# A change to a kernel

A Trainium2 kernel in raw Bass. Each change is traced through the code before it is run; then its result is given, and at the end why.

## The inputs

From the reference program:

~~~python
D_MODEL = 1024
BATCH = 1
SEQ = 256
DEPTH = 2
CTX_LEN = 256
GRID_W = 64
N_MOD = 9
D_FF = 2816
EPS = 1e-6
A_HEADS = 4
A_HEAD_DIM = 128
A_WIDTH = A_HEADS * A_HEAD_DIM
MLSTM_CHUNK = 128
CONV_W = 3
B_GROUPS = 4
B_GROUP_DIM = 128
B_WIDTH = B_GROUPS * B_GROUP_DIM
SGU_CHUNK = 128
EVEN_IN = 4 * A_WIDTH + 4 * A_HEADS + 2 * B_WIDTH
EVEN_MIX = A_WIDTH + B_WIDTH
C_HEADS = 16
C_KV_HEADS = 4
C_GROUP = C_HEADS // C_KV_HEADS
C_HEAD_DIM = 64
WINDOW = 128
ATTN_BLOCK = 128
ODD_QKV = (C_HEADS + 2 * C_KV_HEADS) * C_HEAD_DIM
ROPE_BASE = 10000.0
N_EVEN = (DEPTH + 1) // 2
N_ODD = DEPTH // 2
f32 = jnp.float32
DEPTH_2 = 1
N_ATTN_HEADS = 16
QK_NOPE_DIM = 64
QK_ROPE_DIM = 32
V_HEAD_DIM = 64
Q_LORA_RANK = 384
KV_LORA_RANK = 256
ROPE_THETA = 10000.0
Q_BLOCK = 128
ATTN_SCALE = (QK_NOPE_DIM + QK_ROPE_DIM) ** -0.5
N_SSD_HEADS = 16
SSD_HEAD_DIM = 64
SSD_GROUPS = 2
HEADS_PER_GROUP = N_SSD_HEADS // SSD_GROUPS
SSD_STATE = 128
SSD_CONV = 5
SSD_CHUNK = 128
FFN_CONV = 3
def setup_inputs(seed=0):
    out = dict(first_inputs(seed))
    for name, value in second_inputs(seed + 1).items():
        if name != "x":
            out[name + "_2"] = value
    return out
def setup_inputs(seed=0):
    import zlib
    import numpy as np
    out = dict(_drawn_inputs(seed))
    spreads = {}
    factors = {'mlstm_norm': 8.0,
     'sgu_norm': 6.77,
     'sgu_b': 3.428,
     'attn_sink': 25.867,
     'q_norm_2': 8.0,
     'ssd_conv_b_2': 5.676,
     'ssd_d_2': 7.098,
     'ffn_conv_b_2': 8.0}
    for name, (base, spread) in spreads.items():
        noise = np.random.default_rng([zlib.crc32(name.encode()), seed]).standard_normal(out[name].shape)
        drawn = base * np.exp(spread * noise) if base else spread * noise
        out[name] = __import__('jax').numpy.asarray(drawn.astype(out[name].dtype))
    for name, factor in factors.items():
        out[name] = (out[name] * factor).astype(out[name].dtype)
    return out
~~~

## The kernel

This version passes the check below. Parts that the changes do not touch are left out, as marked.

~~~python
from contextlib import ExitStack
import numpy as np
import concourse.bass as bass
from concourse import mybir
ALU = mybir.AluOpType
ACT = mybir.ActivationFunctionType
AX = mybir.AxisListType
F32 = mybir.dt.float32
F32R = mybir.dt.float32r
P = 128
D = 1024
KD = D // P
SEQ = 256
TOK = 2 * SEQ
TT = TOK // P
# ... lines 16 to 18 left out
KF = F // P
N_MOD = 9
N_MOD_2 = 6
HEADS = 4
HEAD = 128
W_A = HEADS * HEAD
GROUPS_B = 4
W_B = GROUPS_B * P
# ... lines 27 to 29 left out
ROPE_BASE = 10000.0
GRID_W = 64
# ... lines 32 to 39 left out
S_HEADS = 16
S_DIM = 64
S_GROUPS = 2
S_STATE = 128
S_PER = S_HEADS // S_GROUPS
D_INNER = S_HEADS * S_DIM
# ... lines 46 to 81 left out
    col = (np.arange(SEQ) % GRID_W).astype(np.float32)
    n_freq = C_DIM // 4
    inv = np.float32(ROPE_BASE) ** (-np.arange(n_freq, dtype=np.float32) / np.float32(n_freq))
# ... lines 85 to 91 left out
    inv = np.float32(ROPE_BASE) ** (-np.arange(0, axis, 2, dtype=np.float32) / np.float32(axis))
# ... lines 93 to 102 left out
class Line:
    def __init__(self, semaphore):
        self.semaphore, self.count, self.steps, self.passed = semaphore, 0, [], {}
    def wait(self, *marks):
        for m in marks:
# ... lines 108 to 112 left out
            if self.passed.get(id(m.semaphore), 0) < m.value:
                self.passed[id(m.semaphore)] = m.value
                self.steps.append((None, m.semaphore, m.value))
    def do(self, emit, *after, counted=True):
        self.wait(*after)
        if counted:
            self.count += 1
            self.steps.append((emit, self.semaphore, 1))
        else:
            self.steps.append((emit, None, 0))
        return Mark(self.semaphore, self.count)
    def load(self, out, in_, semaphore, value, *after):
        self.wait(*after)
        self.steps.append((lambda e: e.dma_start(out, in_), semaphore, 16))
        return Mark(semaphore, value)
    def last(self):
        return Mark(self.semaphore, self.count)
# ... lines 130 to 137 left out
class Buffers:
    def __init__(self, buffers):
        self.free = [(b, ()) for b in buffers]
    def take(self):
        return self.free.pop(0)
    def give(self, buffer, *marks):
        self.free.append((buffer, marks))
class Chunk:
    pass
class Program:
    def __init__(self, nc, dram, mem, sems, order):
        self.nc, self.dram, self.mem, self.sems = nc, dram, mem, sems
# ... lines 150 to 155 stand in the diff
        self.chunks = {}
        self.raw_free = [None] * RAW_SLOTS
        self.split_free = [None] * SPLIT_SLOTS
# ... lines 159 to 163 left out
    def tt(self, out, a, b, op, *after, line=None):
        return (line or self.DVE).do(lambda e: e.tensor_tensor(out, a, b, op), *after)
    def copy(self, out, a, *after):
        return self.DVE.do(lambda e: e.tensor_copy(out, a), *after)
    def ts(self, out, a, s1, s2, op0, op1, *after):
        if op1 is None:
            return self.DVE.do(lambda e: e.tensor_scalar(out, a, s1, None, op0), *after)
        return self.DVE.do(lambda e: e.tensor_scalar(out, a, s1, s2, op0, op1), *after)
    def stt(self, out, a, s, b, op0, op1, *after):
        return self.DVE.do(lambda e: e.scalar_tensor_tensor(out=out, in0=a, scalar=s, in1=b, op0=op0, op1=op1),
                           *after)
    def act(self, out, in_, func, *after, **kw):
        return self.ACT.do(lambda e: e.activation(out, in_, func, **kw), *after)
    def mm(self, out, lhs, rhs, start, stop, *after, counted=False):
        return self.PE.do(lambda e: e.matmul(out, lhs, rhs, start=start, stop=stop, skip_group_check=True),
                          *after, counted=counted)
    def turn(self, out, in_, *after, counted=False):
        ident = self.mat("ident")[0:in_.shape[0], 0:in_.shape[0]]
# ... lines 182 to 186 left out
        return self.mm(out, wl, xh, False, stop, counted=counted)
# ... lines 188 to 190 left out
    def vec(self, name, i=0, n=1):
        at = VECTORS[name][0] + i
        return self.mem["vectors"][:, at:at + n]
    def mat(self, name):
        at = MATRICES.index(name) * P
        return self.mem["matrices"][:, at:at + P]
    def barrier(self):
        marks = [x.last() for x in (self.PE, self.ACT, self.DVE, self.POOL) if x.count]
        for x in (self.PE, self.ACT, self.DVE, self.POOL, self.SP):
            x.wait(*marks)
        return marks
    def load_ahead(self):
        while self.loaded < len(self.order):
            i = self.loaded
            name, at, width, _ = self.order[i]
# ... lines 206 to 213 left out
            c.landed = self.SP.load(raw, self.dram[name][at, :, 0:width], self.sems["raw"][slot],
# ... lines 215 to 218 left out
        name, at, width, parts = self.order[i]
# ... lines 220 to 228 left out
        c.ready = self.split(c.hi, c.lo, c.raw, c.landed, self.split_free[s])
        self.raw_free[slot] = c.ready
    def next_chunk(self, name, at, width, parts=True):
# ... lines 232 to 265 left out
    def side_step(self, n=1):
        for _ in range(n):
            if not self.side:
                return
            name, k, sec, q, pair, dest, bias, _ = self.side.pop(0)
            chunk = self.next_chunk(name, k + sec * 4 + q, CHUNK, parts=False)
            w = chunk.raw.rearrange("p (k n) -> p k n", k=KD)
            bank, free = self.banks.take()
            for kt in range(KD):
                g = kt % 4
                m = self.mm(bank[32 * g:32 * g + 32, 0:256], self.mem["silu_c"][:, pair, kt, :], w[:, kt, :],
                            kt < 4, kt >= 4, chunk.ready, free, self.silu_c_ready, counted=kt == KD - 1)
            self.done_with(chunk, m)
            row, row_free = self.temps.take()
            m = self.act(row[:, 0:256], bank[:, 0:256], ACT.Copy, m, row_free)
            self.banks.give(bank, m)
            self.end_side()
            self.side_open = (row, m, dest, bias, sec * KD + 2 * q)
    side_open = None
    def end_side(self):
        if self.side_open is None:
            return
        row, ready, dest, bias, at = self.side_open
        self.side_open = None
        bank, free = self.banks.take()
        for j in range(2):
            m = self.mm(bank[:, 2 * j:2 * j + 2], row[:, j * P:(j + 1) * P], self.mat("sum_groups")[:, 0:2],
                        True, True, ready, free, counted=j == 1)
        self.temps.give(row, m)
        m = self.tt(dest[:, at:at + 2, :], bank[:, 0:4].rearrange("p (j s) -> p j s", j=2),
                    self.vec(bias[0], bias[1] + at, 2).unsqueeze(2).broadcast_to((P, 2, 2)), ALU.add, m)
        self.banks.give(bank, m)
    def section(self, dest, sec, op, value):
        view = dest[:, sec * KD:(sec + 1) * KD, :]
        return self.ts(view, view, value, None, op, None, self.DVE.last())
    def finish_side(self):
# ... lines 302 to 361 stand in the diff
    def project(self, name, at, ktiles, cols, n, sources, ready, finish, first=True, last=True,
                banks=None, tokens=False, col0=0):
        chunk = self.next_chunk(name, at, ktiles * cols)
# ... lines 365 to 367 left out
        for t in range(cols // P):
            bank, free = self.banks.take() if banks is None else banks[t]
            for k in range(ktiles):
                c = slice(t * P, (t + 1) * P)
                xh, xl = sources(k)
                m = self.mm3(bank[:, 0:n], (hi[:, k, c], lo[:, k, c]), (xh, xl), first and k == 0,
                             last and k == ktiles - 1, chunk.ready, free, ready[k] if ready else None,
                             counted=k == ktiles - 1)
            out.append((bank, m))
        self.done_with(chunk, m)
        if last:
# ... lines 379 to 381 left out
    def project_group(self, specs, n, sources, ready):
        opened = []
        for name, at, cols, finish in specs:
            chunk = self.next_chunk(name, at, KD * cols)
            parts = [x.rearrange("p (k n) -> p k n", k=KD) for x in (chunk.hi, chunk.lo)]
# ... lines 387 to 397 left out
        for _, _, banks, finish in opened:
            for t, (bank, m) in enumerate(banks):
                finish(t, bank, m)
    def project_tokens(self, name, at, ktiles, cols, tiles, sources, ready, finish, view=None):
# ... lines 402 to 404 left out
        for pair in range(len(tiles) // 2):
            bank, free = self.banks.take()
            for j in range(2):
                tt = tiles[2 * pair + j]
                for k in range(ktiles):
                    xh, xl = sources(k, tt)
                    m = self.mm3(bank[:, j * cols:(j + 1) * cols], (xh, xl), (hi[:, k, :], lo[:, k, :]), k == 0,
                                 k == ktiles - 1, chunk.ready, free, ready[k] if ready else None,
                                 counted=k == ktiles - 1)
            if pair == len(tiles) // 2 - 1:
                self.done_with(chunk, m)
            finish(pair, bank, m)
    def n_parts(self, k, n=TOK):
        return self.mem["n_hi"][:, k, 0:n], self.mem["n_lo"][:, k, 0:n]
    def add_gated(self, bank, m, k, gate, n, final=True):
        h = self.mem["h"]
        for s in range(n // SEQ):
            at = slice(s * SEQ, (s + 1) * SEQ)
            e = self.stt(h[:, k, at], bank[:, at], gate(k, s), h[:, k, at], ALU.mult, ALU.add, m)
        self.banks.give(bank, e)
        self.h_ready[k] = e
# ... lines 426 to 432 stand in the diff
        t, free = self.temps.take()
        m = self.act(t[:, 0:n], g_bank[:, 0:n], ACT.Silu, g_mark, free)
        self.banks.give(g_bank, m)
        m = self.tt(t[:, 0:n], t[:, 0:n], u_bank[:, 0:n], ALU.mult, m, u_mark)
        self.banks.give(u_bank, m)
        return t, m
    def hidden(self, w_in, w_out, n, ready, gate, finish):
        a_hi, a_lo = self.mem["a_hi"], self.mem["a_lo"]
# ... lines 441 to 447 stand in the diff
        def gated(j, found):
            t, m = gate(j, n, *found[0], *found[1])
            slot = self.a_next % A_SLOTS
# ... lines 451 to 454 left out
        def outward(half):
            tiles = list(range(half * (KF // 2), (half + 1) * (KF // 2)))
            parts = [tiles[0:6], tiles[6:11]]
            for q in range(D // 256):
                banks = None
                for i, part in enumerate(parts):
                    at = w_out[1] + (half * (D // 256) + q) * 2 + i
                    banks = self.project(w_out[0], at, len(part), 256, n,
# ... lines 463 to 465 left out
                                         first=i == 0, last=i == 1,
                                         banks=None if banks is None else [(b, mk) for b, mk in banks])
            for j in tiles:
                self.a_free[placed[j][0]] = self.PE.last()
        half = KF // 2
        found = [{}, {}]
        self.side_step()
# ... lines 473 to 479 left out
        for j in range(half + 1, KF):
            inward(j)
        outward(1)
# ... lines 483 to 491 stand in the diff
        sb = mem["stage"][:, 4 * P:8 * P].rearrange("c (g p) -> c g p", g=GROUPS_B)
        src = lambda k: self.n_parts(k)
        src_t = lambda k, tt: (mem["n_hi"][:, k, tt * P:(tt + 1) * P], mem["n_lo"][:, k, tt * P:(tt + 1) * P])
        def conv(base, out):
            def finish(t, bank, m):
                tile = base + t
                x, free = self.temps.take()
                xv = x[:, :].rearrange("p (s t) -> p s t", s=2)
                bv = bank[:, :].rearrange("p (s t) -> p s t", s=2)
                w = lambda tap: self.vec("conv", tap * 8 + tile)
                m = self.act(x[:, :], bank[:, :], ACT.Copy, m, free, scale=w(1))
                m = self.stt(xv[:, :, 1:SEQ], bv[:, :, 0:SEQ - 1], w(0), xv[:, :, 1:SEQ], ALU.mult, ALU.add, m)
                m = self.stt(xv[:, :, 0:SEQ - 1], bv[:, :, 1:SEQ], w(2), xv[:, :, 0:SEQ - 1], ALU.mult, ALU.add, m)
                self.banks.give(bank, m)
                m = self.act(out[:, tile % 4, :], x[:, :], ACT.Silu, m)
                self.temps.give(x, m)
            return finish
# ... lines 509 to 521 left out
        small = mem["small"]
        gates = small[:, 0:TT * 16].rearrange("p (t g) -> p t g", t=TT)
        gate_marks = []
        def store_gates(pair, bank, m):
            e = self.tt(gates[:, 2 * pair:2 * pair + 2, :], bank[:, 0:32].rearrange("p (t g) -> p t g", t=2),
                        self.vec("gate_b", 0, 16).unsqueeze(1).broadcast_to((P, 2, 16)), ALU.add, m)
            self.banks.give(bank, e)
            gate_marks.append(e)
# ... lines 530 to 538 left out
                self.banks.give(bank, m)
            self.project_tokens("even_in", 10 + c, KD, 256, range(TT), src_t, ready, store_vb)
        ss = small[:, 64:64 + TT]
        for tt in range(TT):
# ... lines 543 to 549 stand in the diff
        n_read = self.PE.last()
        for g in range(GROUPS_B):
            bank, free = self.banks.take()
            for tt in range(TT):
                m = self.mm(bank[:, tt * P:(tt + 1) * P], vb[:, tt, g * P:(g + 1) * P], ws_t[:, g, :], True, True,
                            m2, tables, free, counted=tt == TT - 1)
            t, free = self.temps.take()
            m = self.stt(t[:, :].rearrange("p (t c) -> p t c", t=TT), bank[:, :].rearrange("p (t c) -> p t c", t=TT),
                         self.vec("sgu", g), sb[:, g, :].unsqueeze(1).broadcast_to((P, TT, P)), ALU.mult, ALU.add,
                         m, free)
            self.banks.give(bank, m)
            m = self.tt(t[:, :], t[:, :], u_t[:, g, :], ALU.mult, m, self.ACT.last())
            m = self.split(mem["n_hi"][:, 4 + g, :], mem["n_lo"][:, 4 + g, :], t[:, :], m, n_read)
            self.temps.give(t, m)
            b_done.append(m)
        self.barrier()
        gv = gates.rearrange("p t (d w h) -> p t d w h", d=2, w=2)
        lf = small[:, 96:96 + 8 * TT].rearrange("p (t d h) -> p t d h", t=TT, d=2)
        e1 = small[:, 128:128 + 8 * TT].rearrange("p (t d h) -> p t d h", t=TT, d=2)
        c_col = small[:, 160:160 + 8 * TT].rearrange("p (t d h) -> p t d h", t=TT, d=2)
        for tt in range(TT):
            m = self.log_one_plus_exp(lf[:, tt], e1[:, tt], gv[:, tt, :, 1, :], -1.0, gate_marks,
                                      small[:, 192:200].rearrange("p (d h) -> p d h", d=2))
        m = self.ts(lf, lf, -1.0, None, ALU.mult, None, m)
        bank, free = self.banks.take()
        bv = bank[:, 0:8 * TT].rearrange("p (t d h) -> p t d h", t=TT, d=2)
        for tt in range(TT):
            for d in range(2):
                tri = self.mat(("tri_f", "tri_b")[d])
                m2 = self.mm(bv[:, tt, d, :], tri, lf[:, tt, d, :], True, True, m, free, counted=True)
        m = self.tt(c_col, gv[:, :, :, 0, :], bv, ALU.subtract, m2)
        self.banks.give(bank, m)
# ... lines 582 to 592 stand in the diff
        for c in range(4):
            self.project("even_out", c, KD, 256, n, src, [m] * KD,
                         lambda t, bank, mk, c=c: self.add_gated(bank, mk, 2 * c + t, self.mod_scale(dest, 5), n))
        self.barrier()
    def log_one_plus_exp(self, out, e1, x, sign, after, tmp):
        m = self.ts(tmp, x, -1.0, None, ALU.mult, None, *after, self.DVE.last())
        m = self.tt(e1, tmp, x, ALU.min, m)
        m = self.act(e1, e1, ACT.Exp, m)
        m = self.ts(tmp, e1, 1.0, None, ALU.add, None, m)
        ln = self.act(out, tmp, ACT.Ln, m)
        m = self.stt(e1, tmp, 1.0, e1, ALU.subtract, ALU.subtract, m)
        r = self.DVE.do(lambda e: e.reciprocal(tmp, tmp), m, ln)
        m = self.tt(e1, e1, tmp, ALU.mult, r)
        m = self.tt(out, out, e1, ALU.subtract, m, ln)
        m = self.ts(tmp, x, sign, 0.0, ALU.mult, ALU.max, m)
        return self.tt(out, out, tmp, ALU.add, m)
    def mlstm(self, q_t, k_t, v, lf, c_col, m_cols):
        mem, small = self.mem, self.mem["small"]
        h_sum = mem["e_vb"]
        scale = HEAD ** -0.5
# ... lines 613 to 616 left out
        wide = lambda ap: ap.rearrange("p (h t) -> p h t", h=HEADS)
        ones = self.mat("ones")
# ... lines 619 to 622 left out
        for step in range(TT):
            for d in range(2):
# ... lines 625 to 630 left out
                for h in range(HEADS):
# ... lines 632 to 634 left out
                    mc = self.mm(c_bank[:, at], c_col[:, tt, d, h:h + 1].broadcast_to((P, P)), self.mat("ident"),
                                 True, True, c_free, m_cols, counted=h == HEADS - 1)
# ... lines 637 to 746 left out
        x, free = self.temps.take()
# ... lines 748 to 751 left out
        bank, free = self.banks.take()
# ... lines 753 to 759 left out
    def softmax(self, bank, m, scale, sink, out, out_free):
        slot = self.soft_n % 8
        self.soft_n += 1
        small, at = self.mem["small"], 8 * slot
        top, total = small[:, at:at + 1], small[:, at + 1:at + 2]
# ... lines 765 to 767 left out
        else:
            m = self.ts(top, top, -scale, sink[1], ALU.mult, ALU.min, m)
        p, free = self.temps.take()
        m = self.act(p[:, :], bank[:, :], ACT.Exp, m, free, scale=scale, bias=top, accum_out=total)
        self.banks.give(bank, m)
        if sink is not None:
            extra = small[:, at + 2:at + 3]
            m = self.act(extra, sink[0], ACT.Exp, m, bias=top)
            m = self.tt(total, total, extra, ALU.add, m)
        m = self.DVE.do(lambda e: e.reciprocal(total, total), m)
        m = self.ts(p[:, :], p[:, :], total, None, ALU.mult, None, m)
        self.soft_free[slot] = m
        t_bank, free = self.banks.take()
        for k in range(TT):
            m2 = self.turn(t_bank[:, k * P:(k + 1) * P], p[:, k * P:(k + 1) * P], m, free, counted=k == TT - 1)
        self.temps.give(p, m2)
        m = self.act(out, t_bank[:, :].rearrange("p (k q) -> p k q", k=TT), ACT.Copy, m2, out_free)
        self.banks.give(t_bank, m)
# ... lines 786 to 794 stand in the diff
        near = mem["stage"][:, 2 * SEQ:4 * SEQ].rearrange("q (b k) -> q b k", b=X_TILES)
        src_t = lambda k, tt: (mem["n_hi"][:, k, tt * P:(tt + 1) * P], mem["n_lo"][:, k, tt * P:(tt + 1) * P])
        swap = self.mat("swap")
        def store_k(t, bank, m):
            e = self.act(k_t[:, t, SEQ:TOK], bank[:, SEQ:TOK], ACT.Copy, m)
            self.rope(k_t[:, t, 0:SEQ], bank, e, P, cos, sin, swap, tables)
        self.project("odd_kv", 0, KD, 256, TOK, lambda k: self.n_parts(k), ready, store_k)
# ... lines 802 to 808 left out
        n_read = self.PE.last()
        neg = mem["small"][:, 128:144]
# ... lines 811 to 815 left out
        ready = [None] * KD
        for kv in range(C_KV):
            low = (kv % 2) * C_DIM
            rows = slice(low, low + C_DIM)
            for qb in range(X_TILES):
# ... lines 821 to 841 left out
                tiles = slice((kv // 2) * 4, (kv // 2) * 4 + 4)
                at = slice(qb * P, (qb + 1) * P)
                m = self.split(mem["n_hi"][rows, tiles, at], mem["n_lo"][rows, tiles, at],
                               t[rows, :].rearrange("p (j q) -> p j q", j=4), m, n_read)
                self.temps.give(t, m)
        for c in range(4):
            self.project("odd_out", c, KD, 256, SEQ, lambda k: self.n_parts(k, SEQ), [m] * KD,
                         lambda t, bank, mk, c=c: self.add_gated(bank, mk, 2 * c + t, self.mod_scale(dest, 5), SEQ))
        self.barrier()
    def second_mixer(self, dest):
        mem, small = self.mem, self.mem["small"]
# ... lines 853 to 861 stand in the diff
        src_x = lambda k: self.n_parts(k, SEQ)
        src_t = lambda k, tt: (mem["n_hi"][:, k, tt * P:(tt + 1) * P], mem["n_lo"][:, k, tt * P:(tt + 1) * P])
# ... lines 864 to 880 stand in the diff
            self.project("in_q", c, KD, (256, P)[c], SEQ, src_x, ready, lambda t, bank, m: found.append((bank, m)))
        m_cq = latent(found, SEQ, "q_norm", Q_RANK, cq)
        found = []
        self.project("in_kv", 0, KD, 256, TOK, src, ready, lambda t, bank, m: found.append((bank, m)))
        m_ckv = latent(found, TOK, "kv_norm", KV_RANK, ckv)
        def store_kr(t, bank, m):
# ... lines 887 to 890 left out
            self.m_kr = self.rope_from(kr[0:QD, 0:SEQ], x, e, QD, cos, sin, self.mat("turn"), tables)
        self.project("in_kr", 0, KD, P, TOK, src, ready, store_kr)
        def store_z(c):
            def finish(t, bank, m):
                self.banks.give(bank, self.act(z_t[:, 2 * c + t, :], bank[:, 0:SEQ], ACT.Silu, m))
            return finish
        for c in range(4):
            self.project("in_z", c, KD, 256, SEQ, src_x, ready, store_z(c))
        def conv(base, n):
            def finish(t, bank, m):
                tile = base + t
                s = n // SEQ
                x, free = self.temps.take()
                xv = x[:, 0:n].rearrange("p (s t) -> p s t", s=s)
                bv = bank[:, 0:n].rearrange("p (s t) -> p s t", s=s)
                w = lambda tap: self.vec("sconv_w", tap * 12 + tile)
                m = self.act(x[:, 0:n], bank[:, 0:n], ACT.Identity, m, free, scale=w(2),
                             bias=self.vec("sconv_b", tile))
                for tap in (0, 1, 3, 4):
                    off = tap - 2
                    o = slice(max(0, -off), SEQ - max(0, off))
                    i = slice(max(0, off), SEQ - max(0, -off))
                    m = self.stt(xv[:, :, o], bv[:, :, i], w(tap), xv[:, :, o], ALU.mult, ALU.add, m)
                self.banks.give(bank, m)
                out = xs_t[:, tile, 0:n] if tile < 8 else b_t[:, tile - 8, 0:n] if tile < 10 else c_t[:, tile - 10, :]
                m = self.act(out, x[:, 0:n], ACT.Silu, m)
                self.temps.give(x, m)
# ... lines 918 to 932 left out
        mix = mem["m_mix"]
        parts = lambda k: (mem["y_hi"][:, k, :], mem["y_lo"][:, k, :])
        for q in range(4):
            banks = None
            for i in range(2):
                banks = self.project("mix_out", 2 * q + i, KD, 256, SEQ, lambda k, i=i: parts(8 * i + k), None,
                                     lambda t, bank, m, q=q: self.banks.give(
                                         bank, self.act(mix[:, 2 * q + t, :], bank[:, 0:SEQ], ACT.Copy, m)),
                                     first=i == 0, last=i == 1, banks=banks)
        self.post_norm(mix, dest, 2, "mix_post")
    def post_norm(self, mix, dest, sec, weight, last=False):
# ... lines 944 to 960 stand in the diff
        xs, bt, y, state = mem["s_xs"], mem["s_b"], mem["s_y"], mem["s_state"]
        cb = mem["s_cb"]
        at = 64 + 32 * TT
        da = small[:, at:at + 32 * TT].rearrange("p (t g) -> p t g", t=TT)
        col = small[:, at + 128:at + 256].rearrange("p (t g) -> p t g", t=TT)
        e1 = small[:, at + 256:at + 288]
        tmp = small[:, at + 288:at + 320]
        neg_a = small[:, at + 320:at + 352]
        m = None
        for tt in range(TT):
            m = self.log_one_plus_exp(da[:, tt, :], e1, dt[:, tt, :], 1.0, [m], tmp)
        m = self.DVE.do(lambda e: e.tensor_copy(dt, da), m)
        m2 = self.act(neg_a, self.vec("a_log", 0, 32), ACT.Exp)
        m2 = self.ts(neg_a, neg_a, -1.0, None, ALU.mult, None, m2)
        m_da = self.tt(da, dt, neg_a.unsqueeze(1).broadcast_to((P, TT, 32)), ALU.mult, m, m2)
        bank, free = self.banks.take()
        for tt in range(TT):
            for d in range(2):
                g = slice(tt * 32 + d * 16, tt * 32 + d * 16 + 16)
                m = self.mm(bank[:, g], self.mat(("tri_f", "tri_b")[d]), da[:, tt, d * 16:d * 16 + 16], True, True,
                            m_da, free, counted=tt == TT - 1 and d == 1)
        m_col = self.ts(col, bank[:, 0:32 * TT].rearrange("p (t g) -> p t g", t=TT), -1.0, None, ALU.mult, None, m)
        self.banks.give(bank, m_col)
        for tt in range(TT):
            for half in range(2):
                bank, free = self.banks.take()
                for j in range(4):
                    m = self.turn(bank[:, j * P:(j + 1) * P], xs_t[:, 4 * half + j, tt * P:(tt + 1) * P], free,
                                  counted=j == 3)
# ... lines 990 to 996 left out
        bank, free = self.banks.take()
        for tt in range(X_TILES):
            for g in range(S_GROUPS):
                o = (tt * S_GROUPS + g) * P
                m = self.mm(bank[:, o:o + P], b_t[:, g, tt * P:(tt + 1) * P], c_t[:, g, tt * P:(tt + 1) * P], True,
                            True, free, counted=True)
# ... lines 1003 to 1006 left out
        wide = lambda ap: ap.rearrange("p (h l) -> p h l", h=4)
# ... lines 1008 to 1010 left out
        for d in range(2):
# ... lines 1012 to 1014 left out
            for step, tt in enumerate(order):
# ... lines 1016 to 1023 left out
                if tt < X_TILES:
                    cols = slice(tt * P, (tt + 1) * P)
                    for quad in range(4):
# ... lines 1027 to 1049 left out
                        for j in range(4):
# ... lines 1051 to 1054 left out
                            m = self.mm(out, state[:, h * S_DIM:(h + 1) * S_DIM], ce[:, j * P:(j + 1) * P], False,
                                        True, m_state, m3, counted=j == 3)
# ... lines 1057 to 1076 left out
                for g in range(S_GROUPS):
                    m = self.tt(heads(xd[g][:, :]), heads(xd[g][:, :]),
                                w[:, g * S_PER:(g + 1) * S_PER].unsqueeze(2).broadcast_to((P, S_PER, S_DIM)),
                                ALU.mult, m1, m_xd, self.PE.last())
                    bank, free = self.banks.take()
                    gc = slice(g * 512, (g + 1) * 512)
                    m4 = self.mm(bank[:, :], bt[:, tt, g * P:(g + 1) * P], xd[g][:, :], True, True, m, free,
                                 counted=True)
                    if step == 0:
                        m5 = self.copy(state[:, gc], bank[:, :], m4)
                    else:
                        sv = state[:, gc].rearrange("p (h e) -> p h e", h=S_PER)
                        m5 = self.tt(sv, sv, fade[:, g * S_PER:(g + 1) * S_PER].unsqueeze(2).broadcast_to(
                            (P, S_PER, S_DIM)), ALU.mult, m4, m2, self.DVE.last())
                        m5 = self.tt(state[:, gc], state[:, gc], bank[:, :], ALU.add, m5)
                    self.banks.give(bank, m5)
                    self.temps.give(xd[g], m4)
                m_state = m5
        for k in range(KD):
# ... lines 1096 to 1112 stand in the diff
        n = 0
        free_g = None
        for g in range(M_HEADS // HEADS_AT_ONCE):
# ... lines 1116 to 1119 left out
            for h in range(HEADS_AT_ONCE):
                bank, free = self.banks.take()
                for k in range(3):
                    m = self.mm3(bank[0:QD, 0:SEQ], (hi[:, k, h, :], lo[:, k, h, :]),
                                 (cq[0][:, k, :], cq[1][:, k, :]), k == 0, k == 2, chunk.ready, free, counted=k == 2)
# ... lines 1125 to 1142 left out
            for pair in range(2):
                bank, free = self.banks.take()
                for j in range(2):
                    tt = 2 * pair + j
                    c = slice(tt * P, (tt + 1) * P)
                    for k in range(2):
                        m = self.mm3(bank[:, j * 256:(j + 1) * 256].rearrange("p (h c) -> p h c", h=HEADS_AT_ONCE),
                                     (ckv[0][:, k, c], ckv[1][:, k, c]),
                                     (hi[:, k, :, NOPE:P], lo[:, k, :, NOPE:P]), k == 0, k == 1, free,
                                     counted=k == 1)
# ... lines 1153 to 1156 left out
            for h in range(HEADS_AT_ONCE):
# ... lines 1158 to 1165 left out
                rows = slice((h % 2) * V_DIM, (h % 2) * V_DIM + V_DIM)
                out, free = self.banks.take()
                for k in range(TT):
                    m = self.mm(out[rows, 0:SEQ], v_g[:, k, h * V_DIM:(h + 1) * V_DIM], buf[:, k, :], k == 0,
                                k == TT - 1, done, v_ready, free, counted=k == TT - 1)
# ... lines 1171 to 1177 left out
                self.temps.give(t, m)
            free_g = self.PE.last()
    def second_ffn(self, dest):
# ... lines 1181 to 1187 stand in the diff
            w = lambda tap: self.vec("fconv_w", tap * KF + j)
            m = self.act(t[:, 0:n], g_bank[:, 0:n], ACT.Identity, g_mark, free, scale=w(1),
                         bias=self.vec("fconv_b", j))
            m = self.stt(t[:, 1:n], g_bank[:, 0:n - 1], w(0), t[:, 1:n], ALU.mult, ALU.add, m)
            m = self.stt(t[:, 0:n - 1], g_bank[:, 1:n], w(2), t[:, 0:n - 1], ALU.mult, ALU.add, m)
# ... lines 1193 to 1198 left out
        def finish(k, bank, m, final):
            if k in seen:
                e = self.tt(acc[:, k, :], acc[:, k, :], bank[:, 0:SEQ], ALU.add, m, self.DVE.last())
            else:
                e = self.copy(acc[:, k, :], bank[:, 0:SEQ], m)
            seen.add(k)
            self.banks.give(bank, e)
        self.hidden(("up", 0), ("down", 0), SEQ, ready, gate, finish)
        self.post_norm(acc, dest, 5, "ffn_post", last=True)
    def compose(self):
        mem, dram, sems = self.mem, self.dram, self.sems
# ... lines 1210 to 1212 left out
        h_in = [self.SP.load(mem["h"][:, :, :], dram["tokens"], sems["h"], 16)]
# ... lines 1214 to 1216 left out
        self.DVE.wait(zero)
# ... lines 1218 to 1230 left out
        self.h_ready = [h_in[0]] * KD
        self.squares = []
        for k in range(KD):
            self.add_square(k, TOK)
        def scales(dest, ones_, halves):
            for s in ones_:
                self.section(dest, s, ALU.add, 1.0)
            for s in halves:
                self.section(dest, s, ALU.mult, half)
        self.ffn_with_gate("ffn_in", 0, "ffn_out", 0, mods[0], (0, 1, 2), TOK)
        self.finish_side()
        scales(mods[0], [4, 7], [8])
        self.even_mixer(mods[0])
        self.modulation("ada", 36, 0, mods[1], ("ada_b", N_MOD * KD), [1, 0, 2, 3, 4, 5, 6, 7, 8])
        self.ffn(("ffn_in", KF), ("ffn_out", 16), mods[0], (6, 7, 8), TOK)
        self.finish_side()
# ... lines 1247 to 1266 stand in the diff
        self.second_ffn(mod_2)
# ... lines 1268 to 1274 stand in the diff
                state["halved"] = True
                self.section(dest, secs[2], ALU.mult, 0.5)
                self.DVE.wait(self.DVE.last())
            self.add_gated(bank, m, k, self.mod_scale(dest, secs[2]), n, final)
        self.hidden((w_in, i), (w_out, o), n, ready, self.silu_gate, finish)
def build(nc, dram):
    base = [16512]
    mem = {}
    def place(name, shape, dtype=F32, at=None):
        width = 4
        for s in shape[1:]:
            width *= s
        offset = base[0] if at is None else at
        t = nc.alloc_sbuf_tensor_at(name, shape, dtype, offset=offset)
        if at is None:
            base[0] += (width + 31) // 32 * 32
        return t
    mem["h"] = place("h", [P, KD, TOK])
    n_at = base[0]
    mem["n_hi"] = place("n_hi", [P, KD, TOK], F32R)
    mem["n_lo"] = place("n_lo", [P, KD, TOK], F32R)
    a_at = base[0]
    mem["a_hi"] = place("a_hi", [P, A_SLOTS, TOK], F32R)
    mem["a_lo"] = place("a_lo", [P, A_SLOTS, TOK], F32R)
# ... lines 1299 to 1301 left out
    mem["temps"] = [place(f"temp{i}", [P, TOK]) for i in range(TEMPS)]
    mem["matrices"] = place("matrices", [P, len(MATRICES) * P])
    mem["vectors"] = place("vectors", [P, N_VECTORS])
    mem["stage"] = place("stage", [P, 8 * P])
# ... lines 1306 to 1312 stand in the diff
    K = 1024
    for i, x in enumerate(("e_q", "e_k", "e_v", "e_o", "e_u", "e_vb")):
        mem[x] = place(x, [P, 4, TOK], at=a_at + i * 8 * K)
    mem["e_c0"] = place("e_c0", [P, HEADS, HEAD], at=n_at)
    mem["e_c1"] = place("e_c1", [P, HEADS, HEAD], at=n_at + 2 * K)
    mem["e_extra"] = [place(f"e_extra{i}", [P, TOK], at=n_at + 16 * K + i * 2 * K) for i in range(4)]
    mem["o_q"] = place("o_q", [P, KD, SEQ], at=a_at)
    mem["o_k"] = place("o_k", [P, 2, TOK], at=a_at + 8 * K)
# ... lines 1321 to 1324 left out
    mem["m_ckh"] = place("m_ckh", [P, 2, TOK], F32R, at=a_at + 6 * K)
    mem["m_ckl"] = place("m_ckl", [P, 2, TOK], F32R, at=a_at + 10 * K)
    mem["m_kr"] = place("m_kr", [P, TOK], at=a_at + 14 * K)
# ... lines 1328 to 1345 left out
    mem["banks"] = [nc.alloc_psum_tensor(f"bank{i}", [P, 512], F32) for i in range(8)]
    with ExitStack() as stack:
        def semaphore(name):
            return stack.enter_context(nc.semaphore(name))
        sems = {x: semaphore(f"s_{x}") for x in ("pe", "act", "dve", "sp", "pool", "matrices", "vectors", "h",
                                                 "stage", "out")}
        sems["raw"] = [semaphore(f"s_raw{i}") for i in range(RAW_SLOTS)]
        first = Program(nc, dram, mem, sems, None)
        first.compose()
        program = Program(nc, dram, mem, sems, first.asked)
# ... lines 1356 to 1359 left out
        def _(engine):
            program.SP.run(engine)
        @block.tensor
        def _(engine):
# ... lines 1364 to 1370 left out
def chunks(w, cols, width=None):
# ... lines 1372 to 1389 left out
def kernel(**inputs):
# ... lines 1391 to 1446 left out
    dram = {k: nc.dram_tensor(k, v.shape, F32, kind="ExternalInput").ap() for k, v in arrays.items()}
    dram["out"] = nc.dram_tensor("out", (P, KD, SEQ), F32, kind="ExternalOutput").ap()
# ... lines 1449 to 1451 left out
~~~

## The check

Each version is built for the chip and then run in the instruction-level simulator with its race detector on. The run must end, and the outputs must be finite and agree with the reference within bounds. A version can fail by a data race, a semaphore race, a deadlock, NaN or inf, wrong values, a read of memory that it has not written, or a refusal by the build. The simulator fills memory that was never written with NaN and refuses most reads of bytes that still belong to an earlier tile.

## Change 1, to the kernel above

~~~diff
--- before.py
+++ after.py
@@ -150,6 +150,7 @@
         self.PE, self.ACT, self.DVE, self.SP, self.POOL = (Line(sems[n]) for n in ("pe", "act", "dve", "sp", "pool"))
         self.banks = Buffers(mem["banks"])
         self.temps = Buffers(mem["temps"])
+        self.columns = Buffers(mem["columns"])
         self.order = order
         self.asked = []
         self.loaded = self.prepared = self.finished = 0
@@ -302,60 +303,81 @@
         while self.side:
             self.side_step()
         self.end_side()
-    def square_sum(self, tiles, n, *after):
+    def sum_columns(self, bank, at, squares, tokens, first, last, *after):
+        for tt in range(tokens // P):
+            m = self.mm(bank[:, at + tt:at + tt + 1], squares[:, tt * P:(tt + 1) * P],
+                        self.mat("ones")[0:squares.shape[0], 0:1], first and tt == 0, last, *after,
+                        counted=tt == tokens // P - 1)
+        return m
+    def rstd(self, bank, tiles, width, *after):
+        col, free = self.columns.take()
+        inv = col[:, 0:tiles]
+        m = self.act(inv, bank[:, 0:tiles], ACT.Sqrt, *after, free, scale=1.0 / width, bias=self.mem["eps"][:, 0:1])
+        self.banks.give(bank, m)
+        m = self.DVE.do(lambda e: e.reciprocal(inv, inv), m)
+        wide, free = self.banks.take()
+        m = self.spread(wide, inv, tiles, m, free)
+        self.columns.give(col, m)
+        return wide, m
+    def spread(self, bank, columns, tiles, *after):
+        for tt in range(tiles):
+            m = self.mm(bank[:, tt * P:(tt + 1) * P], columns[:, tt:tt + 1].broadcast_to((P, P)),
+                        self.mat("ident"), True, True, *after, counted=tt == tiles - 1)
+        return m
+    def norm_of(self, tiles, n, width, *after):
         bank, free = self.banks.take()
         for i, t in enumerate(tiles):
             sq, sq_free = self.temps.take()
             m = self.act(sq[0:t.shape[0], 0:n], t, ACT.Square, sq_free, *after)
-            m = self.mm(bank[:, 0:n], self.mat("ones")[0:t.shape[0], :], sq[0:t.shape[0], 0:n], i == 0,
-                        i == len(tiles) - 1, m, free, counted=True)
+            m = self.sum_columns(bank, 0, sq[0:t.shape[0], 0:n], n, i == 0, i == len(tiles) - 1, m, free)
             self.temps.give(sq, m)
-        return bank, m
-    def rstd(self, out, total, width, *after):
-        eps = self.mem["eps"][0:out.shape[0], 0:1]
-        m = self.act(out, total, ACT.Sqrt, *after, scale=1.0 / width, bias=eps)
-        return self.DVE.do(lambda e: e.reciprocal(out, out), m)
+        return self.rstd(bank, n // P, width, m)
+    def load_root_table(self):
+        self.act(self.mem["eps"][:, 1:2], self.mem["eps"][:, 0:1], ACT.Sqrt, self.ACT.last())
     def add_square(self, k, n):
         if not self.squares:
             self.square_bank, self.square_free = self.banks.take()
             self.square_count = 0
+            self.load_root_table()
         sq, free = self.temps.take()
         m = self.act(sq[:, 0:n], self.mem["h"][:, k, 0:n], ACT.Square, free, self.h_ready[k])
         self.squares.append((sq, m, n))
-        if len(self.squares) > 2 and self.square_count < len(self.squares) - 2:
+        if self.square_count < len(self.squares) - 2:
             self.sum_square()
     def sum_square(self):
         sq, m, n = self.squares[self.square_count]
         first, last = self.square_count == 0, self.square_count == KD - 1
-        m = self.mm(self.square_bank[:, 0:n], self.mat("ones"), sq[:, 0:n], first, last, m, self.square_free,
-                    counted=True)
+        m = self.sum_columns(self.square_bank, 0, sq[:, 0:n], n, first, last, m, self.square_free)
         self.temps.give(sq, m)
         self.square_count += 1
         return m
-    def h_square_sum(self, n):
+    def h_rstd(self, n):
         while self.square_count < KD:
             m = self.sum_square()
         self.squares = []
-        return self.square_bank, m
+        return self.rstd(self.square_bank, n // P, D, m)
     squares = ()
     def norm(self, scale, shift, n, *after):
         h, n_hi, n_lo = self.mem["h"], self.mem["n_hi"], self.mem["n_lo"]
-        bank, m = self.h_square_sum(n)
-        inv, free = self.temps.take()
-        m = self.rstd(inv[:, 0:n], bank[:, 0:n], D, m, free)
-        self.banks.give(bank, m)
-        ready = []
-        for k in range(KD):
-            t, free = self.temps.take()
-            for s in range(n // SEQ):
-                at = slice(s * SEQ, (s + 1) * SEQ)
-                a = self.stt(t[:, at], h[:, k, at], scale(k, s), inv[:, at], ALU.mult, ALU.mult, m, free, after)
+        inv, m = self.h_rstd(n)
+        ready, scaled = [], []
+        parts = [(s, slice(s * SEQ, (s + 1) * SEQ)) for s in range(n // SEQ)]
+        def finish():
+            k, t, marks = scaled.pop(0)
+            for (s, at), a in zip(parts, marks):
                 b = self.act(n_hi[:, k, at], t[:, at], ACT.Identity, a, bias=shift(k, s))
                 c = self.stt(n_lo[:, k, at], t[:, at], shift(k, s), n_hi[:, k, at].bitcast(F32), ALU.add,
                              ALU.subtract, b)
             self.temps.give(t, c)
             ready.append(c)
-        self.temps.give(inv, c)
+        for k in range(KD):
+            t, free = self.temps.take()
+            scaled.append((k, t, [self.stt(t[:, at], h[:, k, at], scale(k, s), inv[:, at], ALU.mult, ALU.mult, m,
+                                           free, after) for s, at in parts]))
+            if k:
+                finish()
+        finish()
+        self.banks.give(inv, self.DVE.last())
         return ready
     def mod_scale(self, dest, sec):
         return lambda k, s: dest[:, sec * KD + k, s:s + 1]
@@ -426,7 +448,7 @@
         if final:
             self.add_square(k, n)
     def ffn(self, w_in, w_out, dest, secs, n):
-        ready = self.norm(self.mod_scale(dest, secs[1]), self.mod_scale(dest, secs[0]), n, self.h_ready)
+        ready = self.norm(self.mod_scale(dest, secs[1]), self.mod_scale(dest, secs[0]), n)
         self.hidden(w_in, w_out, n, ready, self.silu_gate,
                     lambda k, bank, m, final: self.add_gated(bank, m, k, self.mod_scale(dest, secs[2]), n, final))
     def silu_gate(self, j, n, g_bank, g_mark, u_bank, u_mark):
@@ -441,7 +463,7 @@
         placed = {}
         def inward(j):
             found = {}
-            self.side_step()
+            self.side_step(2)
             self.project(w_in[0], w_in[1] + j, KD, 2 * P, n, lambda k: self.n_parts(k, n), ready,
                          lambda t, bank, m: found.__setitem__(t, (bank, m)))
             gated(j, found)
@@ -483,9 +505,8 @@
     def even_mixer(self, dest):
         mem = self.mem
         n = TOK
-        ready = self.norm(self.mod_scale(dest, 4), self.mod_scale(dest, 3), n, self.h_ready)
-        self.finish_side()
         self.barrier()
+        ready = self.norm(self.mod_scale(dest, 4), self.mod_scale(dest, 3), n)
         q_t, k_t, v, o_t, u_t, vb = (mem[x] for x in ("e_q", "e_k", "e_v", "e_o", "e_u", "e_vb"))
         tables = self.SP.load(mem["stage"][:, :], self.dram["even_tables"], self.sems["stage"], 16)
         ws_t = mem["stage"][:, 0:4 * P].rearrange("q (g p) -> q g p", g=GROUPS_B)
@@ -543,7 +564,8 @@
             sq, free = self.temps.take()
             m = self.act(sq[:, :], vb[:, tt, :], ACT.Square, free, self.ACT.last(), accum_out=ss[:, tt:tt + 1])
             self.temps.give(sq, m)
-        m = self.rstd(ss, ss, W_B, m)
+        m = self.act(ss, ss, ACT.Sqrt, m, scale=1.0 / W_B, bias=mem["eps"][:, 0:1])
+        m = self.DVE.do(lambda e: e.reciprocal(ss, ss), m)
         for tt in range(TT):
             m2 = self.ts(vb[:, tt, :], vb[:, tt, :], ss[:, tt:tt + 1], None, ALU.mult, None, m)
         b_done = []
@@ -582,11 +604,10 @@
         self.mlstm(q_t, k_t, v, lf, c_col, m)
         h_sum = mem["e_vb"][:, :, :]
         for h in range(HEADS):
-            bank, m = self.square_sum([h_sum[:, h, :]], n, self.DVE.last())
+            bank, m = self.norm_of([h_sum[:, h, :]], n, HEAD, self.DVE.last())
             inv, free = self.temps.take()
-            m = self.rstd(inv[:, :], bank[:, :], HEAD, m, free)
+            m = self.tt(inv[:, :], bank[:, :], h_sum[:, h, :], ALU.mult, m, free)
             self.banks.give(bank, m)
-            m = self.tt(inv[:, :], inv[:, :], h_sum[:, h, :], ALU.mult, m)
             m = self.stt(inv[:, :], inv[:, :], self.vec("mnorm", h), o_t[:, h, :], ALU.mult, ALU.mult, m)
             m = self.split(mem["n_hi"][:, h, :], mem["n_lo"][:, h, :], inv[:, :], m, self.PE.last())
             self.temps.give(inv, m)
@@ -786,9 +807,8 @@
         return m
     def odd_mixer(self, dest):
         mem = self.mem
-        ready = self.norm(self.mod_scale(dest, 4), self.mod_scale(dest, 3), TOK, self.h_ready)
-        self.finish_side()
         self.barrier()
+        ready = self.norm(self.mod_scale(dest, 4), self.mod_scale(dest, 3), TOK)
         q_t, k_t, v = mem["o_q"], mem["o_k"], mem["o_v"]
         tables = self.SP.load(mem["stage"][:, :], self.dram["odd_tables"], self.sems["stage"], 32)
         cos, sin = mem["stage"][:, 0:SEQ], mem["stage"][:, SEQ:2 * SEQ]
@@ -853,9 +873,8 @@
         wsc = small[:, 0:2 * KD].rearrange("p (k s) -> p k s", k=KD)
         m = self.tt(wsc, dest[:, KD:2 * KD, :], self.vec("mix_pre", 0, KD).unsqueeze(2).broadcast_to((P, KD, 2)),
                     ALU.mult, self.DVE.last())
-        ready = self.norm(lambda k, s: wsc[:, k, s:s + 1], self.mod_scale(dest, 0), TOK, self.h_ready, m)
-        self.finish_side()
         self.barrier()
+        ready = self.norm(lambda k, s: wsc[:, k, s:s + 1], self.mod_scale(dest, 0), TOK, m)
         tables = self.SP.load(mem["stage"][:, 0:2 * SEQ], self.dram["mla_tables"], self.sems["stage"], 48)
         cos, sin = mem["stage"][:, 0:SEQ], mem["stage"][:, SEQ:2 * SEQ]
         src = lambda k: self.n_parts(k)
@@ -864,17 +883,15 @@
         cq, ckv, kr = (mem["m_cqh"], mem["m_cql"]), (mem["m_ckh"], mem["m_ckl"]), mem["m_kr"]
         z_t, xs_t, b_t, c_t = mem["m_z"], mem["m_xs"], mem["m_b"], mem["m_c"]
         def latent(banks, n, weight, width, parts):
-            total, m = self.square_sum([b[:, 0:n] for b, _ in banks], n, [mk for _, mk in banks])
-            inv, free = self.temps.take()
-            m = self.rstd(inv[:, 0:n], total[:, 0:n], width, m, free)
-            self.banks.give(total, m)
+            inv, m = self.norm_of([b[:, 0:n] for b, _ in banks], n, width, [mk for _, mk in banks])
             for k, (bank, _) in enumerate(banks):
                 t, free = self.temps.take()
-                e = self.stt(t[:, 0:n], bank[:, 0:n], self.vec(weight, k), inv[:, 0:n], ALU.mult, ALU.mult, m, free)
+                e = self.ts(t[:, 0:n], bank[:, 0:n], self.vec(weight, k), None, ALU.mult, None, free)
                 self.banks.give(bank, e)
+                e = self.tt(t[:, 0:n], t[:, 0:n], inv[:, 0:n], ALU.mult, m, e)
                 e = self.split(parts[0][:, k, 0:n], parts[1][:, k, 0:n], t[:, 0:n], e)
                 self.temps.give(t, e)
-            self.temps.give(inv, e)
+            self.banks.give(inv, e)
             return e
         found = []
         for c in range(2):
@@ -944,17 +961,14 @@
         small = self.mem["small"]
         gw = small[:, 0:KD]
         m0 = self.tt(gw, dest[:, sec * KD:(sec + 1) * KD, 0], self.vec(weight, 0, KD), ALU.mult, self.DVE.last())
-        bank, m = self.square_sum([mix[:, k, :] for k in range(KD)], SEQ, self.ACT.last(), self.DVE.last())
-        inv, free = self.temps.take()
-        m = self.rstd(inv[:, 0:SEQ], bank[:, 0:SEQ], D, m, free)
-        self.banks.give(bank, m)
+        inv, m = self.norm_of([mix[:, k, :] for k in range(KD)], SEQ, D, self.ACT.last(), self.DVE.last())
         h = self.mem["h"]
         for k in range(KD):
             e = self.stt(mix[:, k, :], mix[:, k, :], gw[:, k:k + 1], inv[:, 0:SEQ], ALU.mult, ALU.mult, m, m0)
             self.h_ready[k] = self.tt(h[:, k, 0:SEQ], h[:, k, 0:SEQ], mix[:, k, :], ALU.add, e)
             if not last:
                 self.add_square(k, SEQ)
-        self.temps.give(inv, e)
+        self.banks.give(inv, e)
     def ssd(self, dt):
         mem, small = self.mem, self.mem["small"]
         xs_t, b_t, c_t, z_t = mem["m_xs"], mem["m_b"], mem["m_c"], mem["m_z"]
@@ -1096,17 +1110,14 @@
             m = self.stt(y[:, k, :], xs_t[:, k, 0:SEQ], self.vec("ssd_d", k), y[:, k, :], ALU.mult, ALU.add,
                          self.DVE.last())
             m = self.tt(y[:, k, :], y[:, k, :], z_t[:, k, :], ALU.mult, m)
-        bank, m = self.square_sum([y[:, k, :] for k in range(KD)], SEQ, m)
-        inv, free = self.temps.take()
-        m = self.rstd(inv[:, 0:SEQ], bank[:, 0:SEQ], D_INNER, m, free)
-        self.banks.give(bank, m)
+        inv, m = self.norm_of([y[:, k, :] for k in range(KD)], SEQ, D_INNER, m)
         for k in range(KD):
             t, free = self.temps.take()
             e = self.stt(t[:, 0:SEQ], y[:, k, :], self.vec("ssd_norm", k), inv[:, 0:SEQ], ALU.mult, ALU.mult, m,
                          free, self.PE.last())
             e = self.split(mem["y_hi"][:, 8 + k, :], mem["y_lo"][:, 8 + k, :], t[:, 0:SEQ], e)
             self.temps.give(t, e)
-        self.temps.give(inv, e)
+        self.banks.give(inv, e)
     def latent_attention(self, cq, ckv, kr, cos, sin):
         mem = self.mem
         p_free = [None, None]
@@ -1181,7 +1192,7 @@
         mem, small = self.mem, self.mem["small"]
         wsc = small[:, 16:16 + KD]
         m = self.tt(wsc, dest[:, 4 * KD:5 * KD, 0], self.vec("ffn_pre", 0, KD), ALU.mult, self.DVE.last())
-        ready = self.norm(lambda k, s: wsc[:, k:k + 1], self.mod_scale(dest, 3), SEQ, self.h_ready, m)
+        ready = self.norm(lambda k, s: wsc[:, k:k + 1], self.mod_scale(dest, 3), SEQ, m)
         acc = mem["f_out"]
         def gate(j, n, g_bank, g_mark, u_bank, u_mark):
             t, free = self.temps.take()
@@ -1247,20 +1258,18 @@
         scales(mods[1], [1, 4, 7], [2, 8])
         self.modulation("mod_2", 0, 1, mod_2, ("b_mod", 0), [0, 1, 2, 3, 4, 5])
         self.ffn(("ffn_in", 2 * KF), ("ffn_out", 32), mods[1], (0, 1, 2), TOK)
+        self.finish_side()
         self.odd_mixer(mods[1])
         scales(mod_2, [1, 4], [])
         self.ffn(("ffn_in", 3 * KF), ("ffn_out", 48), mods[1], (6, 7, 8), SEQ)
         h = mem["h"]
-        bank, m = self.h_square_sum(SEQ)
-        inv, free = self.temps.take()
-        m = self.rstd(inv[:, 0:SEQ], bank[:, 0:SEQ], D, m, free)
-        self.banks.give(bank, m)
+        inv, m = self.h_rstd(SEQ)
         ctx_in = self.SP.load(h[:, :, SEQ:TOK], dram["ctx_2"], sems["h"], 32, self.barrier())
         for k in range(KD):
             e = self.stt(h[:, k, 0:SEQ], h[:, k, 0:SEQ], self.vec("final", k), inv[:, 0:SEQ], ALU.mult, ALU.mult, m)
             self.h_ready[k] = [e, ctx_in]
             self.add_square(k, TOK)
-        self.temps.give(inv, e)
+        self.banks.give(inv, e)
         self.barrier()
         self.second_mixer(mod_2)
         self.barrier()
@@ -1268,7 +1277,7 @@
         out = self.SP.load(dram["out"], h[:, :, 0:SEQ], sems["out"], 16, self.h_ready)
         self.SP.wait(out)
     def ffn_with_gate(self, w_in, i, w_out, o, dest, secs, n):
-        ready = self.norm(self.mod_scale(dest, secs[1]), self.mod_scale(dest, secs[0]), n, self.h_ready)
+        ready = self.norm(self.mod_scale(dest, secs[1]), self.mod_scale(dest, secs[0]), n)
         state = {"halved": False}
         def finish(k, bank, m, final):
             if not state["halved"]:
@@ -1306,7 +1315,8 @@
     mem["mods"] = [place(f"mod{i}", [P, N_MOD * KD, 2]) for i in range(2)]
     mem["mod_2"] = place("mod_2", [P, N_MOD_2 * KD, 2])
     mem["silu_c"] = place("silu_c", [P, 2, KD, 32])
-    mem["small"] = place("small", [P, 768])
+    mem["small"] = place("small", [P, 640])
+    mem["columns"] = [place(f"column{i}", [P, 8]) for i in range(4)]
     mem["zeros"] = place("zeros", [P, 8])
     mem["eps"] = place("eps", [P, 8])
     assert base[0] <= 229368, base[0]
~~~

### Trace

1. Hunks in order.
- Program init: `self.columns = Buffers(mem["columns"])`.
- Norm helpers: `square_sum` becomes `norm_of` with `sum_columns`, `rstd` and `spread`. Totals sit in PSUM columns 0..tiles-1, the root in an SBUF column tile, the spread result in a second PSUM bank. `load_root_table` writes `eps[:, 1:2]`. `norm` runs one k behind in its second half.
- `ffn`, `second_ffn`, `ffn_with_gate`: `self.h_ready` is dropped from the waits.
- `inward`: `side_step(2)`.
- `even_mixer`, `odd_mixer`, `second_mixer`: `finish_side` removed, barrier before the norm.
- even `ss`: inlined Sqrt and reciprocal.
- even heads, `latent`, `post_norm`, `ssd`, final norm: the inverse is read from PSUM.
- compose: `finish_side` before `odd_mixer`.
- build: `small` 768 to 640, four `column` tiles of [P, 8].

2. `sum_columns` values. Each matmul has lhs `squares[:, tt*P:(tt+1)*P]` [128,128] and rhs `ones[:, 0:1]`, so the output [128,1] at column tt holds the per-token sum over partitions. Does one start flag serve four columns? At k=0, tt=0 start is True, which clears the bits of the bank in all four quadrants. At tt=1..3 start is False with clear bits, so those matmuls overwrite. At k=3 and k=7 start is False and bits are set, so they add. The Trainium skill's PSUM page allows exactly this: `first_mm` on the first matmul in the bank only, with groups on disjoint columns. Had start been True for each tt, nothing would be lost at k=0 either. Sums are right.

3. `spread`: lhs `columns[:, tt:tt+1].broadcast_to((P, P))`, rhs ident, so out[m, n] = inv[n], the token row on every partition. Each has start True; tt=1 clears bits of tt=0's columns but not its data, and nothing accumulates there afterwards. All 512 (or 256) columns read later are written, as tiles = n // P. The form matches the shown c_col matmul's shapes, and both operands are F32 in SBUF.

4. Column tile life. ACT writes `col[:, 0:tiles]` after `free`; DVE's reciprocal waits on that ACT mark; PE waits on the reciprocal; `self.columns.give(col, m)` carries the PE mark of the last `spread` matmul. The next writer of the same tile, four calls later, waits on it. Only columns that were written are read.

5. Bank life. The total bank goes back with the Sqrt mark, and its PE accumulations preceded Sqrt by `*after`. The wide bank goes back with `self.DVE.last()` in `norm`, `e` in `post_norm`, final, `ssd` and `latent`; each comes at or after the last DVE read. In `ssd` and `latent`, `e` is the split's mark, which follows the DVE operation that read inv. No engine touches the wide bank while DVE reads it. Can the pool of eight run dry? `latent` for q holds three found banks, plus a total or a wide bank: four. `post_norm` holds wide and the square bank. The side step takes one and returns it. Far below eight.

6. PSUM operand count. `norm`: h in SBUF, inv in PSUM. `post_norm`: mix and inv. Even heads: bank and h_sum. `latent` would have had two PSUM tensors, but it now scales first: `self.ts(t, bank, vec, None, ALU.mult, None, free)`, then `self.tt(t, t, inv, ...)`. One PSUM tensor per instruction in all.

7. That `ts` waits only on `free`. Is bank's PE write ordered? ACT Square waited on every mk, PE's sums waited on the squares, Sqrt on PE, and the DVE reciprocal, earlier in DVE's stream, on Sqrt. DVE cannot start the `ts` until that wait has passed. The ACT reads of the bank are finished too, as PE's sums followed them. Closed by `m = self.DVE.do(lambda e: e.reciprocal(inv, inv), m)`.

8. Dropped `self.h_ready`. DVE reads `h[:, k, at]`, in most of these calls last written by DVE in `add_gated`; a same-engine read needs a semaphore. `add_square` has ACT wait on `self.h_ready[k]`, for every k up to 7, before the sums that lead to m. So m, a PE mark behind the reciprocal, covers h. It covers the DVE writes to dest and `section` as well: `spread` waits on DVE's count at the reciprocal, which includes all older DVE operations. ACT's bias read of shift waits on `a`, still later.

9. WAR on n_hi: PE read it in the previous projections. `a` waits on m, a PE mark later than them, and matmuls finish in program order. Covered.

10. `norm` pipelining. k=0 takes t0 with no finish; k=1 takes t1, then finishes 0; at k=7 it finishes 6, and the trailing call finishes 7. `ready` has eight entries in order. Two temps are held at once, as many as inv plus t held. The temp is given with c, after ACT's read b.

11. Barrier moved before the norm. Its purpose, by the printed placements, is that `e_q`, `o_q` and the m_ tiles alias a_hi at `a_at`. All outward matmuls are issued before the mixer starts, so the barrier still covers them. The stage load on SP waits on it too, and the norm does not touch stage. Readers of n_hi in the printed projections pass `ready`. `wsc` lives in small and is read by DVE in the norm; its later overwriters follow projections that waited on `ready`.

12. `finish_side` removed. For mods[0] and mods[1] compose shows it before `scales`. For mod_2 it now stands right before `odd_mixer`; nothing is queued after. Side is empty in `second_mixer`.

13. `side_step(2)`: two steps in sequence, each taking one chunk, bank and row; `end_side` returns the previous row inside each step. Peak per step is unchanged, and the chunk order comes from the recording program. Gate section 2 arrives sooner, ahead of the halving.

14. `load_root_table`: ACT reads `eps[:, 0:1]`, writes `eps[:, 1:2]`. Repeats are ordered by `self.ACT.last()`. The read is now earlier: at the first `add_square` in compose, before any PE sum. Who filled eps, and does ACT wait for it? The shown line is `self.DVE.wait(zero)`; the neighbouring lines 1214 to 1216 and 1218 to 1230 are left out. Nothing printed shows an ACT that lacks the wait. The old first Sqrt waited on PE, whose sums waited on ACT squares of h; that printed chain does not itself reach the fill, so the ordering must come from an unprinted one. Left open.

15. `small` at 640. The highest printed slice is `at + 352` = 544, with at = 192. Scratch w and fade are defined in left-out lines, so 96 columns remain for those. Space: small loses 512 bytes, the columns add 4 × 32 = 128, so the total falls by 384 bytes and the assert holds.

16. The inlined `ss` Sqrt waits on the last accumulating Square, and ACT's semaphore covers the earlier ones; reciprocal waits on Sqrt and `ts` on the reciprocal. The final norm: the ctx load waits on the barrier, and `self.h_ready[k] = [e, ctx_in]` feeds the ACT square. In order.

17. Weighing: no printed line yields a fault. Unprinted are the eps fill's order against ACT (a possible race) and small's upper slices (out of bounds). The riskiest new access that is fully printed is `latent`'s `ts` of a PSUM bank without a PE mark, closed by the reciprocal ahead of it on DVE. The forecast is a pass.

Verdict before the run: it passes the check (chance of passing: 77 in 100).

### Result

The version passed the check.

## Why change 1 passed

A near version read memory that it had not written, or went out of bounds:

~~~text
RuntimeError: Attempt to read data for sbuf tensor mod_2_75 (id: 32) accessed memory that's partially uninitialized
~~~

From that version to this one:

~~~diff
--- before.py
+++ after.py
@@ -1259,4 +1259,5 @@
         self.modulation("mod_2", 0, 1, mod_2, ("b_mod", 0), [0, 1, 2, 3, 4, 5])
         self.ffn(("ffn_in", 2 * KF), ("ffn_out", 32), mods[1], (0, 1, 2), TOK)
+        self.finish_side()
         self.odd_mixer(mods[1])
         scales(mod_2, [1, 4], [])
~~~

The easiest place to break was the modulation queue. `side_step` works one entry behind: each pop leaves its result in `self.side_open`, and within `side_step` only the next pop's `end_side` adds it into `dest`. With the queue empty, `if not self.side: return` comes before any `end_side`, so the last entry is flushed only by `finish_side`, whose final line is `self.end_side()`.

The change removes `finish_side` from `odd_mixer` and `second_mixer`, and nothing is queued after `self.modulation("mod_2", ...)`. The added `self.finish_side()` before `self.odd_mixer(mods[1])` is therefore the only flush left for mod_2. It precedes `scales(mod_2, [1, 4], [])`, `second_mixer(mod_2)` and `second_ffn(mod_2)`.

The near version differs by exactly that line, and its message says a read of `mod_2_75` met memory "partially uninitialized". The section order ends with 5, and an entry covers two columns from `sec * KD + 2 * q`, so the unflushed pair is likely columns 46 and 47. The likely reader is `post_norm(acc, dest, 5, ...)`, through `dest[:, sec * KD:(sec + 1) * KD, 0]`; the message does not name it. Before the change, the `finish_side` inside `odd_mixer` gave this protection. The rule, that every queue needs a flush before its last section is read, comes from the code, and the message confirms it. How a chip would treat the unwritten columns: not run.

The trace in hindsight. One aside is false: step 2 says that with start True for each tt "nothing would be lost at k=0 either". Each later start would clear the bits of the columns before it, so at k=1 the matmuls onto all columns but the last would overwrite their k=0 sums instead of adding; `first and tt == 0` is needed wherever more than one tile is summed. The code has that form, so the verdict does not depend on the aside. Step 12 decided it: it closed mod_2 with "it now stands right before `odd_mixer`; nothing is queued after". It did not spell out that `side_open` keeps the last row even when the queue is empty, which is why the call matters. Recounts hold: `at + 352` is 544 with `at` 192, 96 columns remain, and 512 less 128 is 384 bytes. Steps 14 and 15 rested on left-out lines: the fill of `eps` and the upper slices of `small`. The pass settles both for the simulator: no race or out-of-bounds read was reported.

To carry over. When a change removes flush calls from a queue that runs one entry behind, check for each queued destination that a flush still stands before the last entry's columns are read; an empty queue does not show that its last result was written.
